# A change to a kernel

A Trainium2 kernel in raw Bass. Each change is traced through the code before it is run; then its result is given, and at the end why.

## The inputs

From the reference program:

~~~python
D_MODEL = 1024
BATCH = 1
SEQ = 256
DEPTH = 1
N_META = 16
GDN_HEADS = 8
GDN_DK = 128
GDN_DV = 128
CONV_WIDTH = 4
CHUNK = 64
ATT_HEADS = 8
ATT_KV_HEADS = 2
ATT_HD = 128
ATT_GROUP = ATT_HEADS // ATT_KV_HEADS
IDX_HEADS = 8
IDX_HD = 64
TOPK_MAX = 256
Q_BLOCK = 128
ROPE_THETA = 10000.0
D_FF = 4 * D_MODEL
EPS = 1e-6
GDN_QK_W = GDN_HEADS * GDN_DK
GDN_V_W = GDN_HEADS * GDN_DV
ATT_Q_W = ATT_HEADS * ATT_HD
ATT_KV_W = ATT_KV_HEADS * ATT_HD
SPLITS = (GDN_QK_W, GDN_QK_W, GDN_V_W, GDN_V_W, GDN_HEADS, GDN_HEADS,
          ATT_Q_W, ATT_KV_W, ATT_KV_W, IDX_HEADS * IDX_HD, IDX_HD, IDX_HEADS,
          D_MODEL, D_MODEL)
N_IN = sum(SPLITS)
GRID_W = 64
CTX_LEN = 256
N_HEADS = 8
HEAD_DIM = D_MODEL // 16
QK_W = N_HEADS * 2 * HEAD_DIM
V_W = N_HEADS * 2 * HEAD_DIM
ATTN_SCALE = HEAD_DIM ** -0.5
ROT_FREQS = HEAD_DIM // 4
ROPE_BASE = 10000.0
LAMBDA_STD = 0.1
F_GROUPS = 4
F_GROUP_DIM = D_MODEL // 8
F_W = F_GROUPS * F_GROUP_DIM
Q_OFF = 0
K_OFF = Q_OFF + QK_W
def setup_inputs(seed=0):
    out = dict(first_inputs(seed))
    for name, value in second_inputs(seed + 1).items():
        if name != "x":
            out[name + "_2"] = value
    return out
def setup_inputs(seed=0):
    import zlib
    import numpy as np
    out = dict(_drawn_inputs(seed))
    spreads = {}
    factors = {'gdn_norm': 3.819,
     'post_mix_norm': 3.606,
     'pre_mlp_norm': 4.044,
     'post_mlp_norm': 4.626,
     'ctx_2': 3.254,
     'b_mod_2': 4.923,
     'norm1_g_2': 8.0,
     'norm2_g_2': 8.0,
     'lam_q1_2': 64.0,
     'lam_k1_2': 8.0,
     'lam_q2_2': 8.0,
     'lam_k2_2': 7.838,
     'subln_g_2': 44.262,
     'b_router_group_2': 8.0,
     'b_router_expert_2': 25.706,
     'final_g_2': 23.389}
    for name, (base, spread) in spreads.items():
        noise = np.random.default_rng([zlib.crc32(name.encode()), seed]).standard_normal(out[name].shape)
        drawn = base * np.exp(spread * noise) if base else spread * noise
        out[name] = __import__('jax').numpy.asarray(drawn.astype(out[name].dtype))
    for name, factor in factors.items():
        out[name] = (out[name] * factor).astype(out[name].dtype)
    return out
~~~

## The kernel

This version passes the check below. Parts that the changes do not touch are left out, as marked.

~~~python
import math
from contextlib import ExitStack
import concourse.bass as bass
import numpy as np
from concourse import mybir
D = 1024
KT = D // 128
META = 16
SEQ = 256
T = META + SEQ
H = 8
CH = 128
# ... lines 13 to 35 left out
MOD_TILES = 6 * D // 128
MOD_UNITS = MOD_TILES // 2
MOD_SLOTS = 4
MOD_GROUPS = [(0, 3), (3, 5), (5, 8), (8, 13), (13, 18)] + [(u, u + 1) for u in range(18, 24)]
MOD_GROUP = max(b - a for a, b in MOD_GROUPS)
MOD_AT = {u: g for g, (a, b) in enumerate(MOD_GROUPS) for u in range(a, b)}
QUAD = 32
def _layout(widths):
    at, out = 0, {}
    for name, w in widths:
        out[name] = (at, w)
        at += w
    return out, at
C1, C1_W = _layout([("ident", 128), ("row_sum", 2 * MOD_GROUP), ("upper", 128), ("rot_att", 128), ("rot_idx", 128),
                    ("cos_att", T), ("sin_att", T), ("cos_idx", T), ("sin_idx", T),
                    ("meta_upper", 128), ("meta_last", 128), ("levels", LEVELS * 128),
                    ("causal", NCH * T), ("head_rows", H)])
C2, C2_W = _layout([("earlier", 128), ("iota", CAP), ("rot_ax", 128), ("cos_ax", SEQ), ("sin_ax", SEQ), ("dft_d", 256),
                    ("dft_n", 4 * SEQ)])
SM, SM_W = _layout([("g_pre_mix", KT), ("g_post_mix", KT), ("g_pre_mlp", KT), ("g_post_mlp", KT),
                    ("g_n1", KT), ("g_n2", KT), ("g_final", KT), ("conv", 24 * 4), ("gdn_norm", 1),
                    ("subln", 1), ("b_mod", MOD_TILES), ("c", KT * 2), ("dt_bias", H), ("a_log", H),
                    ("b_router", 20)])
C2_AT = C1["upper"][0]
WS, WS_W = _layout([("gba", KT * 16), ("ik", KT * 128), ("iw", KT * 8)])
def weight_order():
    order = [("gk", u) for u in range(4)] + [("gq", u) for u in range(4)] + [("gv", u) for u in range(4)]
    order += [("mod", u) for u in range(5)]
    order += [("gz", 0), ("gz", 1)] + [("mod", u) for u in range(5, 8)] + [("gz", 2), ("gz", 3)]
    order += [("aq", u) for u in range(4)] + [("ak", 0)]
    order += [("iq", u) for u in range(2)]
    for u in range(4):
        order += [("gate_a", u), ("bg", u)]
    for u in range(4):
        order += [("gate_b", u), ("bd", u)]
    order += [("wo", u) for u in range(4)]
    order += [("mod", u) for u in range(8, 11)] + [("up", 0)] + [("mod", u) for u in range(11, 13)]
    order += [("up", u) for u in range(1, 16)]
    order += [("down", u) for u in range(16)]
    order += [("mod", u) for u in range(13, 18)] + [("k2", 0)]
    order += [("q2", u) for u in range(4)] + [("k2", u) for u in range(1, 4)] + [("v2", u) for u in range(4)]
    order += [("f2", u) for u in range(2)]
    for half in range(2):
        if half == 0:
            order += [("gate2a", 0)] + [("mod", u) for u in range(18, 22)] + [("gate2a", 1), ("gate2f", 0), ("ao", 0), ("ao", 1)]
        else:
            for u in (2, 3):
                order += [("gate2a", u), ("ao", u)]
        for u in (2 * half, 2 * half + 1):
            order += ([("gate2f", u)] if u else []) + ([("mod", 22 + u)] if u < 2 else [])
        order += [("fo", half)]
    order += [("wo2", u) for u in range(4)]
    for pair in range(PAIRS):
        order += [("e_up", 8 * pair + 4 * j + q) for q in range(4) for j in range(2)]
        order += [("e_down", 4 * pair + 2 * j + q) for q in range(2) for j in range(2)]
    return order
def stream_order(used):
    order = list(used)
    for units, before in (((("up", 0), ("up", 1)), ("mod", 11)), ((("k2", 0), ("q2", 0)), ("mod", 16)), ((("gate2a", 1),), ("mod", 18))):
        for unit in units:
            order.remove(unit)
            order.insert(order.index(before), unit)
    return order
USED = weight_order()
ORDER = stream_order(USED) + [("av", 0)]
CONV_UNITS = 12
SPLIT_KINDS = ("gk", "gq", "gv", "gz", "aq", "ak", "iq", "gate_a", "bg", "gate_b", "bd", "wo", "up", "down", "q2", "k2", "v2", "f2", "gate2a", "ao", "gate2f", "fo", "wo2")
FILLERS = (("gz", 0), ("gz", 1))
PLAIN_UNITS = (("gk", 0),) + FILLERS
CONV_SPLIT = CONV_UNITS - 1
SPLIT_UNITS = [unit for unit in USED if unit[0] in SPLIT_KINDS and unit not in PLAIN_UNITS]
SPLIT = {unit: d for d, unit in enumerate(SPLIT_UNITS)}
FIRST_EXPERT = ORDER.index(("e_up", 0))
BASE, REST = divmod(FIRST_EXPERT, SLOTS)
MORE = 12
EXPERT_SLOTS = SLOTS + MORE
EARLY, MIDDLE, LATE = [3, 4], [2] + list(range(5, MORE)), [1, 0]
AHEAD = EARLY + MIDDLE
MAX_EXTRA = 2 * SEQ // CAP
SINGLE_UNITS = EXPERT_UNITS // 2
# ... lines 116 to 121 stand in the diff
        self.eng, self.sem, self.n = eng, sem, 0
    def __call__(self, ins):
        self.n += 1
        ins.then_inc(self.sem, 1)
    def settle(self):
        self.eng.wait_ge(self.sem, self.n)
class Banks:
    def __init__(self, full, free):
        self.full, self.free = full, free
        self.turn, self.filled, self.freed = 0, [0] * 8, [0] * 8
        self.at, self.full_when, self.free_when = {}, {}, {}
    def take(self, name, drains, bank=None):
        if bank is None:
            bank = self.turn % 8
            self.turn += 1
        before = self.freed[bank]
        self.freed[bank] += drains
        self.at[name] = bank
        self.free_when[name] = self.freed[bank]
        return bank, before
    def fill(self, name):
        bank = self.at[name]
        self.filled[bank] += 1
        self.full_when[name] = (self.full[bank], self.filled[bank])
        return self.full[bank]
def build(nc, stream, h_in, ctx_in, c1_in, c2_in, sm_in, ws_in, wr_in, lam_in, out):
    f32 = mybir.dt.float32
    ALU, ACT, AX = mybir.AluOpType, mybir.ActivationFunctionType, mybir.AxisListType.X
    mul, add, sub = ALU.mult, ALU.add, ALU.subtract
    top = ExitStack()
    with top:
        def sb(stack, name, *shape):
            return stack.enter_context(nc.sbuf_tensor(name, list(shape), f32))
        def sbr(stack, name, *shape):
            return stack.enter_context(nc.sbuf_tensor(name, list(shape), mybir.dt.float32r))
        def sem(name):
            return top.enter_context(nc.semaphore(name))
        _before_ring = sb(top, "before_ring", 128, RING_LEAD)
        with ExitStack() as same:
            ring_low = sbr(same, "ring_low", 128, SLOTS, KT * UNIT_COLS)
        ring = sb(top, "ring", 128, SLOTS, KT * UNIT_COLS)
        _behind_ring = sb(top, "behind_ring", 128, 64 - RING_LEAD)
        with ExitStack() as same:
            c1_rounded = sbr(same, "c1_rounded", 128, C1_W)
        c1 = sb(top, "c1", 128, C1_W)
        sm = sb(top, "sm", 128, SM_W)
        hT = sb(top, "hT", 128, KT, SEQ)
        modT = sb(top, "modT", 128, MOD_TILES, 2)
        silu_c = sb(top, "silu_c", 128, KT, QUAD + 2 * MOD_GROUP - 2)
        with ExitStack() as same:
            yb_low = sbr(same, "yb_low", 128, D)
        mod_rows = sb(top, "mod_rows", 128, MOD_SLOTS, UNIT_COLS)
        a1 = sb(top, "a1", 128, KT, 2)
        a2 = sb(top, "a2", 128, KT)
        with ExitStack() as same:
            beats = sb(same, "beats", 128, 10, 4, 8)
        rB = sb(top, "rB", 128, T)
        root = sb(top, "root", 128, T)
        lam = sb(top, "lam", 128, 8)
        gate_slot = sb(top, "gate_slot", 128, 1)
        warm = sb(top, "warm", 128, 1)
        halves = sb(top, "halves", 128, 6)
        wr = sb(top, "wr", 128, KT, 20)
        def cst(name, rows=128):
            a, w = C1[name]
            return c1[0:rows, a:a + w]
        def small(name):
            a, w = SM[name]
            return sm[:, a:a + w]
        ident, upper = cst("ident"), cst("upper")
        ones, eps = sb(top, "ones", 128, 128)[:, :], sb(top, "eps", 128, 1)[:, :]
        dense = ExitStack()
        with ExitStack() as same:
            masked = sb(same, "masked", 128, 2, 512)
            prod = sb(same, "prod", 128, 2, 512)
            inv = sb(same, "inv", 128, NSYS, 128)
# ... lines 198 to 207 stand in the diff
                low = sb(same, "low", 128, NSYS, 128)
            with ExitStack() as same:
                y_gdn_low = sbr(same, "y_gdn_low", 128, H, SEQ)
            y_gdn = sb(mixer, "y_gdn", 128, H, SEQ)
            av = sb(mixer, "av", 128, 3, KV_HEADS * 128)
            ik = sb(mixer, "ik", 128, T)
# ... lines 214 to 221 stand in the diff
                v_beta = sb(m, "v_beta", 128, NSYS, 128)
                attn = sb(m, "attn", 128, NSYS, 128)
                k_tail = sb(m, "k_tail", 128, NSYS, 128)
                invT = sb(m, "invT", 128, NSYS, 128)
                state = sb(m, "state", 128, 2, H * 128)
                scr = sb(m, "scr", 128, 2, 1024)
                metas = sb(m, "metas", 128, 10, 128)
                mcol = sb(m, "mcol", 128, 4)
# ... lines 230 to 244 stand in the diff
                work = sb(m, "work", 128, 2, T)
                best = sb(m, "best", 128, 8)
                bias = sb(m, "bias", 128, NCH, T)
                lmask = sb(m, "lmask", 128, 2, T)
                prob = sb(m, "prob", 128, 2, T)
# ... lines 250 to 256 stand in the diff
        with ExitStack() as m:
            ctxT = sb(m, "ctxT", 128, KT, CTX)
            with ExitStack() as early:
                _first = sb(early, "before_sq_first", 128, (FT - KT) * 2 * SEQ)
                sq_first = sb(early, "sq_first", 128, KT, SEQ)
                mix_first = sb(early, "mix_first", 128, KT, SEQ)
            up = sbr(m, "up", 128, FT, 2, SEQ)
            with ExitStack() as outer:
                mix = sb(outer, "mix", 128, KT, SEQ)
                sq = sb(outer, "sq", 128, KT, SEQ)
            nMs = sbr(m, "nMs", 128, KT, 2, SEQ)
            hidden_now = sb(m, "hidden_now", 128, 2, 512)
            sq_ctx = sb(m, "sq_ctx", 128, KT, CTX)
            ctx_root = sq_ctx[:, 0, :]
        with ExitStack() as m:
            with ExitStack() as same:
                sq_x1 = sb(same, "sq_x1", 128, KT, SEQ)
            q2 = sb(m, "q2", 128, H, SEQ)
            with ExitStack() as same:
                with ExitStack() as also:
                    merged2_low = sbr(also, "merged2_low", 128, KT, SEQ)
                merged2 = sb(same, "merged2", 128, KT, SEQ)
                merged2_high = sbr(same, "merged2_high", 128, KT, SEQ)
                heads_high = sbr(same, "heads_high", 128, H, SEQ)
                sq_heads = sb(same, "sq_heads", 128, KT, SEQ)
            k2 = sb(m, "k2", 128, H, CTX + SEQ)
            v2 = sb(m, "v2", 128, 4, D)
            f2 = sb(m, "f2", 128, 4, SEQ)
            zdft = sb(m, "zdft", 128, 4, 2, 256)
            aT = sb(m, "aT", 128, 2, 512)
            four_high = sbr(m, "four_high", 128, 4, SEQ)
            four_low = sbr(m, "four_low", 128, 4, SEQ)
            with ExitStack() as same:
                sq1 = sb(same, "sq1", 128, KT, SEQ)
            with ExitStack() as same:
                heads_low = sbr(same, "heads_low", 128, H, SEQ)
            heads = sb(m, "heads", 128, H, SEQ)
            rot3 = sb(m, "rot3", 128, 2, 512)
            stat2 = sb(m, "stat2", 128, 2, 8)
            _stagger_hcl = sb(m, "stagger_hcl", 128, STAGGER)
            with ExitStack() as same:
                _lat = sb(same, "before_esc", 128, 2, KT, SEQ)
                esc = sb(same, "esc", 128, 2, 2, 512)
                gate2 = sb(same, "gate2", 128, 4, 512)
            with ExitStack() as same:
                hcl_plain = sb(same, "hcl_plain", 128, 4, KT, SEQ)
            hcl = sbr(m, "hcl", 128, 4, KT, SEQ)
        dense.close()
        with ExitStack() as m:
            with ExitStack() as same:
                h2tok_low = sbr(same, "h2tok_low", 128, 2, D)
            h2tok = sb(m, "h2tok", 128, 2, D)
            mix2 = h2tok[:, :, :].rearrange("p a (b n) -> p (a b) n", n=SEQ)
            slot_of = sb(m, "slot_of", 128, 2, 2)
            gate_of = sb(m, "gate_of", 128, 2, 2)
            shift = sb(m, "shift", 128, 1)
            with ExitStack() as same:
                pick_first = sb(same, "pick_first", 128, 2, 2 * CAP)
            pick = sbr(m, "pick", 128, 2, 4 * CAP)
            pick_again = sb(m, "pick_again", 128, 2, 2 * CAP)
            spread = sbr(m, "spread", 128, SEQ)
            xs = sb(m, "xs", 128, KT, 4 * CAP)
            with ExitStack() as same:
                cut = sb(same, "cut", 128, 3, N_EXP - 1, MAX_EXTRA)
            with ExitStack() as same:
                yb_high = sbr(same, "yb_high", 128, D)
            yb = sb(m, "yb", 128, D)
            sg = sb(m, "sg", 128, EH)
            hid_rows = sb(m, "hid_rows", 128, EH)
            hid = sb(m, "hid", 128, 4, 2 * CAP)
            unit_step = sb(m, "unit_step", 128, N_EXP)
            plan = m.enter_context(nc.sbuf_tensor("plan", [128, 2 * MAX_EXTRA + 1], mybir.dt.int32))
            used_words = (KT * SEQ + 9 + 6 * 2 * CAP + SEQ + KT * 4 * CAP + D + 2 * EH + 4 * 2 * CAP
                          + N_EXP + 2 * MAX_EXTRA + 1)
            _under_merged2 = sb(m, "under_merged2", 128, 2 * KT * UNIT_COLS + 2 * KT * SEQ + STAGGER + 16 - 272 - used_words)
            more = sb(m, "more", 128, MORE, KT * UNIT_COLS)
        c2 = c1[:, C2_AT:C2_AT + C2_W]
        h2_at = C2_AT + C2["rot_ax"][0]
        h2 = c1[:, h2_at:h2_at + KT * SEQ].rearrange("p (k n) -> p k n", n=SEQ)
        sq2 = h2
# ... lines 337 to 400 left out
        def emptied(eng, name, but=0):
# ... lines 402 to 435 left out
        mix_sq = sem("mix_sq")
# ... lines 437 to 497 left out
        def conv_dst(t):
            kind, j = CONV_TILES[t]
            return {"gk": kc, "gv": vc, "gq": qc}[kind][:, j, :]
# ... lines 501 to 539 left out
        def _(pe):
# ... lines 541 to 647 left out
            for t in range(0, 24, 2):
# ... lines 649 to 653 left out
                else:
                    split_tiles(kind, u, lambda k: nT_high[:, k, :], lambda k: nT_rest[:, k, :], T, names,
# ... lines 656 to 660 left out
            for g, (a, m) in enumerate(AV_TILES):
                dst = take(("avgba", g), 2)
                done(("avgba", g), group(dst[0:m, 0:UNIT_COLS + 24], [(nT[:, k, a:a + m], beside[:, k, :]) for k in range(KT)]))
# ... lines 664 to 668 left out
            done("ik", group(dst[:, 0:T], [(ik_weights[:, k, :], nT[:, k, :]) for k in range(KT)]))
# ... lines 670 to 723 left out
            for h in range(H):
# ... lines 725 to 731 left out
                for ci in range(NCH):
                    k_c, q_c = chunk(kc, h, ci), chunk(qc, h, ci)
# ... lines 734 to 742 left out
            def quarter(u, q):
# ... lines 744 to 747 left out
                for k in range(half * KT // 2, (half + 1) * KT // 2):
                    last = nc.tensor.matmul(dst[:, j * SEQ:(j + 1) * SEQ], by_k(s)[:, k, j * 128:(j + 1) * 128], nT[:, k, META:T],
# ... lines 750 to 801 left out
            for ci in range(NCH):
# ... lines 803 to 816 left out
                for hg in range(2):
# ... lines 818 to 825 left out
                    for j in range(4):
                        h = hg * 4 + j
                        last = group(dst[:, j * 128:(j + 1) * 128],
                                     [(state[:, ci, h * 128:(h + 1) * 128], chunk(qc, h, ci)),
# ... lines 830 to 836 left out
            for u in range(2, 4):
                split_tiles("gz", u, tokens(nT_high), tokens(nT_low), SEQ, [("gz", u)])
# ... lines 839 to 850 left out
            for u in range(4):
                split_tiles("aq", u, tokens(nT_high), tokens(nT_low), SEQ, [("aq", u)])
                if u:
                    rope(u)
            split_tiles("ak", 0, whole(nT_high), whole(nT_low), T, [("ak", 0), ("ak", 1)])
            rope(4)
            split_tiles("iq", 0, tokens(nT_high), tokens(nT_low), SEQ, [("iq", 0)])
            rope(5)
            rope(6)
            split_tiles("iq", 1, tokens(nT_high), tokens(nT_low), SEQ, [("iq", 1)])
            rope(7)
            def first_gate(u, halfway=lambda: None):
                split_tiles("gate_a", u, tokens(nT_high), tokens(nT_low), SEQ, [("gate_a", u)], halfway=halfway)
# ... lines 864 to 870 left out
            for u in range(4):
                if u:
                    first_gate(u)
                split_tiles("bg", u, whole(y_gdn_high), whole(y_gdn_low), SEQ, [("bg", u)],
# ... lines 875 to 894 left out
            def second_gate(u):
                split_tiles("gate_b", u, tokens(nT_high), tokens(nT_low), SEQ, [("gate_b", u)])
# ... lines 897 to 911 left out
            for u in range(4):
                split_tiles("wo", u, whole(merged_high), whole(merged_low), SEQ, [("wo", u)],
# ... lines 914 to 1304 left out
        def _(sp):
            for i in range(4):
                sp.dma_start(qc[:, 2 * i:2 * i + 2, :], h_in[:, 2 * i:2 * i + 2, :]).then_inc(h_loaded[i], 16)
# ... lines 1308 to 1340 left out
        def _(pool):
# ... lines 1342 to 1355 left out
            for n, (l, g) in enumerate(LEVEL_ITEMS[:-4]):
                if n == 2:
                    for h in range(H):
# ... lines 1359 to 1361 left out
                        nc.gpsimd.tensor_tensor(qc[:, h, META:T], qc[:, h, META:T], scr[:, h % 2, 256:512], mul).then_inc(gpsimd_product, 1)
# ... lines 1363 to 1403 left out
        def _(act):
# ... lines 1405 to 1431 left out
            for i in range(4):
                act.wait_ge(h_loaded[i], 16)
                A(vc[:, 2 * i:2 * i + 2, :], qc[:, 2 * i:2 * i + 2, :], ACT.Square).then_inc(in_sq, 1)
# ... lines 1435 to 1438 left out
            for k in range(KT):
                act.wait_ge(nT_ready, k + 1)
                A(nT_high[:, k, :], nT[:, k, :], ACT.Copy).then_inc(nT_high_ready, 1)
            highs(2)
            def l2_square(i):
                act.wait_ge(gpsimd_product, L2_READS[i] + 1)
                src = kc[:, i, :] if i < H else qc[:, 2 * (i - H):2 * (i - H) + 2, META:T]
# ... lines 1446 to 1837 left out
        def _(dve):
# ... lines 1839 to 1870 left out
            for k in range(KT):
                dve.wait_ge(h_loaded[k // 2], 16)
                TS(gained[:, k, :], qc[:, k, :], small("g_pre_mix")[:, k:k + 1], None, mul).then_inc(gained_ready, 1)
            inv_rms("ss_in", T)
            for k in range(KT):
                STT(nT[:, k, :], qc[:, k, :], small("g_pre_mix")[:, k:k + 1], rB[:, 0:T], mul, mul).then_inc(nT_ready, 1)
            dve.wait_ge(sig_ready, 1)
            TT(silu_c[:, :, 2 * MOD_GROUP - 2:2 * MOD_GROUP], small("c").rearrange("p (k n) -> p k n", n=2), a1[:, :, :], mul).then_inc(tri_ready, 1)
            for k in range(KT):
                dve.wait_ge(nT_high_ready, k + 1)
                TT(nT_rest[:, k, :], nT[:, k, :], nT_high[:, k, :], sub).then_inc(nT_rest_ready, 1)
# ... lines 1882 to 1907 left out
            for j in range(4):
                dve.wait_ge(l2_ready, 5 + j)
                q = qc[:, 2 * j:2 * j + 2, META:T]
# ... lines 1911 to 2051 left out
            for n in range(META_LEVELS, len(LEVEL_ITEMS)):
                update_inverse(n)
                if n == 10:
                    dve.wait_ge(*unit_done("gz", 1))
                    TT(nT_low[:, :, :], nT[:, :, :], nT_high[:, :, :], sub).then_inc(nT_low_ready, 1)
# ... lines 2057 to 2087 left out
            def finish_y(j):
# ... lines 2089 to 2095 left out
                step(CP(y_gdn_high[:, 2 * j:2 * j + 2, :], yj))
                step.settle()
                TT(y_gdn_low[:, 2 * j:2 * j + 2, :], yj, y_gdn_high[:, 2 * j:2 * j + 2, :], sub).then_inc(y_ready, 1)
# ... lines 2099 to 2192 left out
            for u in range(4):
# ... lines 2194 to 2203 left out
                step(CP(merged_high[:, 2 * u:2 * u + 2, :], block))
                step.settle()
                TT(merged_low[:, 2 * u:2 * u + 2, :], block, merged_high[:, 2 * u:2 * u + 2, :], sub).then_inc(merged_ready, 1)
# ... lines 2207 to 2708 left out
~~~

## The check

Each version is built for the chip and then run in the instruction-level simulator with its race detector on. The run must end, and the outputs must be finite and agree with the reference within bounds. A version can fail by a data race, a semaphore race, a deadlock, NaN or inf, wrong values, a read of memory that it has not written, or a refusal by the build. The simulator fills memory that was never written with NaN and refuses most reads of bytes that still belong to an earlier tile.

## Change 1, to the kernel above

~~~diff
--- before.py
+++ after.py
@@ -116,6 +116,8 @@
 assert EXPERT_SLOTS >= EXPERT_UNITS and len(EARLY) + len(MIDDLE) <= EXPERT_UNITS
 STAGGER = 48
 RING_LEAD = 24
+PITCH = 320
+HALF_LINE = 32
 BESIDE = KT * (UNIT_COLS + 24)
 class Steps:
     def __init__(self, eng, sem):
@@ -198,10 +200,12 @@
         w_high = sbr(dense, "w_high", 128, 2, KT * UNIT_COLS)
         _stagger = sb(dense, "stagger", 128, STAGGER)
         with ExitStack() as mixer:
+            _before_nT = sb(mixer, "before_nT", 128, 48)
             with ExitStack() as same:
-                nT_low = sbr(same, "nT_low", 128, KT, T)
-            nT = sb(mixer, "nT", 128, KT, T)
-            nT_high = sbr(mixer, "nT_high", 128, KT, T)
+                nT_low = sbr(same, "nT_low", 128, KT, PITCH)[:, :, 0:T]
+            nT = sb(mixer, "nT", 128, KT, PITCH)[:, :, 0:T]
+            nT_high = sbr(mixer, "nT_high", 128, KT, PITCH)[:, :, 0:T]
+            _behind_nT = sb(mixer, "behind_nT", 128, 16)
             with ExitStack() as same:
                 nT_rest = sbr(same, "nT_rest", 128, KT, T)
             with ExitStack() as same:
@@ -214,8 +218,8 @@
             iw = sb(mixer, "iw", 128, NCH, H)
             with ExitStack() as m:
                 kc = sb(m, "kc", 128, H, T)
+                qc = sb(m, "qc", 128, H, T)
                 vc = sb(m, "vc", 128, H, T)
-                qc = sb(m, "qc", 128, H, T)
                 with ExitStack() as same:
                     sums = sb(same, "sums", 128, H * T + 4 * 512)
                     beside = sb(same, "beside", 128, KT, UNIT_COLS + 24)
@@ -230,15 +234,17 @@
                 egl = sb(m, "egl", 128, NSYS)
                 tok = sb(m, "tok", 128, 8, 24)
             with ExitStack() as m:
+                _before_merged = sb(m, "before_merged", 128, HALF_LINE)
                 with ExitStack() as same:
                     merged_low = sbr(same, "merged_low", 128, KT, SEQ)
                 merged = sb(m, "merged", 128, KT, SEQ)
+                _before_merged_high = sb(m, "before_merged_high", 128, 4 * HALF_LINE)
+                with ExitStack() as same:
+                    merged_high = sbr(same, "merged_high", 128, KT, SEQ)
+                y_gdn_high = sbr(m, "y_gdn_high", 128, H, SEQ)
                 gate = sb(m, "gate", 128, 2, 512)
                 iq = sb(m, "iq", 128, 4, SEQ)
                 relu = sb(m, "relu", 128, 2, T)
-                with ExitStack() as same:
-                    merged_high = sbr(same, "merged_high", 128, KT, SEQ)
-                y_gdn_high = sbr(m, "y_gdn_high", 128, H, SEQ)
                 rot1 = sb(m, "rot1", 128, 512)
                 rot2 = sb(m, "rot2", 128, 512)
                 score = sb(m, "score", 128, NCH, T)
@@ -250,7 +256,9 @@
                 probT = sb(m, "probT", 128, 2, 3 * 128)
                 stat = sb(m, "stat", 128, 2, 4)
                 _stagger_dsa = sb(m, "stagger_dsa", 128, STAGGER)
+                _before_y_dsa_low = sb(m, "before_y_dsa_low", 128, HALF_LINE)
                 y_dsa_low = sbr(m, "y_dsa_low", 128, H, SEQ)
+                _behind_y_dsa_low = sb(m, "behind_y_dsa_low", 128, HALF_LINE)
                 aq = sb(m, "aq", 128, H, SEQ)
                 ak = sb(m, "ak", 128, KV_HEADS, T)
                 y_dsa_high = sbr(m, "y_dsa_high", 128, H, SEQ)
~~~

### Trace

1. The diff, hunk by hunk.
 - Hunk 1 adds `PITCH = 320` and `HALF_LINE = 32`.
 - Hunk 2 puts a 48-word filler before `nT`. It gives `nT_low`, `nT` and `nT_high` rows of 320 words, seen through `[:, :, 0:T]`, and adds a 16-word filler behind.
 - Hunk 3 swaps the addresses of `vc` and `qc`.
 - Hunk 4 adds fillers of 32 and 128 words around `merged`, and moves `merged_high` and `y_gdn_high` ahead of `gate`, `iq`, `relu`.
 - Hunk 5 adds 32-word fillers on both sides of `y_dsa_low`.
 No instruction, wait, semaphore or PSUM bank changes. The questions are shape, space and which buffers now share bytes.

2. The padded views. T is 16+256 = 272 and each row is 320. Are any pad words (272..319) read? `nT[:, :, 0:T]` is 8 rows of 272 at pitch 320. `STT(nT[:, k, :], qc[:, k, :], ... rB[:, 0:T]` writes 272 for k = 0, 4 and 7 alike. `A(nT_high[:, k, :], nT[:, k, :], ACT.Copy)` copies 272. `TT(nT_low[:, :, :], nT[:, :, :], nT_high[:, :, :], sub)` is partition plus two free dims [320, 8], [1, 272], within the 4-D pattern form. Matmuls take `nT[:, k, a:a + m]` and `nT[:, k, META:T]`, which end at 272 at the latest. The row step stays inside the partition, within the allocation of 2560 words. The pad is never read.

3. Names that were tensors are now access patterns. Is indexing one again supported? `small("g_pre_mix")[:, k:k + 1]` already indexes a slice of `sm`, and `cst` slices are used likewise. Indexing works the same way, so every printed use is legal. Uses in omitted lines cannot be read.

4. Aliasing of `nT_low` on `nT`. Both are allocated after `before_nT` with KT*320 words, the first released before the second, so they start at the same word with the same pitch. The subtraction is elementwise in place at identical addresses, as it was at pitch 272. `nT_rest` is dense (2176 words) and starts where `y_gdn` starts; it covers `y_gdn` (2048) and 128 words of `av`, the same relation at any base.

5. Offsets, in words from the start of `mixer`, with NCH = 2, KV_HEADS = 2, NSYS = 16. Old: inner stack at 2176+2176+2048+768+272+16 = 7456. New: 48+2560+2560+16+2048+768+272+16 = 8288, a shift of 832.

6. Space. The GDN stack is 3*2176 + 4*2048 + 2048 + 2048 + 1280 + 4 + 16 + 192 = 20308, so it ends at about 28600 (about 27770 before). With `w_high` at 4096 words (UNIT_COLS 256, consistent with `gate` holding 512 for a unit's two tiles) plus 48, that is about 32740 from the dense base. The expert stack there reaches `_under_merged2` sum 4096+4096+48+16-272 = 7984, plus 12*2048, about 32560. The peak grows by less than 200 words, under 800 bytes. SLOTS and LEVELS are in omitted lines, so the absolute total cannot be formed. With SLOTS 6 and LEVELS 7 taken as trial values, the remaining base is about 7993+12288, total about 53,050 words, about 212,200 bytes, under the about 208 KiB that the Trainium skill's SBUF page gives as usable. Nothing shows a refusal, though the margin is thin.

7. The attention stack over the GDN stack, relative to the inner base. GDN new: kc 0..2176, qc ..4352, vc ..6528, v_beta ..8576, attn ..10624, k_tail ..12672, invT ..14720, state ..16768, scr ..18816. Attention new: merged 32..2080, y_gdn_high 2208..4256, gate ..5280, iq ..6304, relu ..6848, rot1 ..7360, rot2 ..7872, score ..8416, y_dsa_low 11456..13504, aq 13536..15584, ak ..16128, y_dsa_high ..18176.

8. `y_gdn_high` is an early write, from `finish_y(j)`. Can it hit a `qc` head still being read by `chunk(qc, h, ci)`? Head h lies at 2176+272h. j=0 writes 2208..2720: heads 0 and 1. j=1 writes 2720..3232: heads 2 and 3. j=2 writes 3232..3744: heads 3, 4, 5. j=3 writes 3744..4256: heads 5, 6, 7. With `hg` groups of four heads, the first two pairs touch only heads of hg=0, and the last two come after hg=1. In the old layout j=1 wrote 5152..5664, reaching head 4 at 5440, and j=3 reached v_beta. The swap keeps `y_gdn_high` on `qc` with milder demands.

9. `gate` moved from kc tail and vc to the last 96 words of qc (head 7) and vc. Its double [2, 512] shape fits `gate_a`/`gate_b`, whose matmuls follow the `ci` loop on TensorE; the Trainium skill's TensorE page says matmuls complete in program order, so a write that waits for that matmul follows the head-7 read. Whether `gz` 0 or 1 ever use it lies in omitted lines.

10. The rest of that overlay. `iq` stays on vc; `relu` moves from vc/qc to vc/v_beta, whose readers must precede its write. rot1, rot2 and score stay on v_beta, y_dsa_low on k_tail/invT, aq on invT/state, ak on state, y_dsa_high on state/scr. The same pairs of buffers meet, shifted by at most a few hundred words.

11. `merged_high` and `y_gdn_high` still share a start, because the first is released before the second. `merged_low` and `merged` likewise, now 32 words later. The `step.settle()` between copy and subtraction is unchanged.

12. The MLP stack over the mixer, absolute. ctxT 0..2048 lies on the filler and `nT` (48..2608) only; before, on `nT` only. sq_first 14336..16384 now meets iq (13568..14592), relu, rot1, rot2, score; mix_first 16384..18432 meets score, work, best, bias, lmask and 88 words of prob. Could they be written while those are alive? They hold results of `wo`, which needs `merged`, which needs `bd`, which needs the attention output made from score, bias and prob. Every reader is upstream by data. Neither covers merged (8320..10368) nor merged_high (10496..12544), which `wo` reads.

13. sq_ctx 23552..25600 was on y_dsa_high (23360..25408); it now meets aq's tail, ak and y_dsa_high from 24416. The old overlap already needed the `bd` reads finished, and the aq and ak matmuls precede `bd` on TensorE. hidden_now now lies on aq alone, less than before. nMs meets prob, probT, stat, y_dsa_low and aq, all consumed before `wo`.

14. Weighing. All moves are address changes with aliases kept in pairs. The riskiest new access is `CP(y_gdn_high[:, 2 * j:2 * j + 2, :], yj)` over `qc`, closed by the wait for `yss` in `finish_y(j)`, whose matmuls follow the `ci` loop on TensorE. Remaining doubt sits with the unseen space total and early users of `gate`. The forecast is a pass.

Verdict before the run: it passes the check (chance of passing: 88 in 100).

### Result

The version passed the check. It also gave the right result on a Trainium2 chip.

## Why change 1 passed

A near version failed with a data race:

~~~text
RaceCondition: Single-core race (core 0)
READ(merged_high) without proper synchronization with prior op WRITE(sq_first) which is Activation instruction #328, but this READ is only synchronized with Activation instructions through #326.
Prior Instruction I-10073 : ACT Activation wait:S[unit_used5]>=8 out=[dt.float32@sq_first_set:[[2048, 128], [1, 512]]] in=[dt.float32@bank0_set:[[512, 128], [1, 512]], 0, 1, 0] func=ActivationFunctionType.Square  update:S[mix_sq]++1
[cut]
~~~

From that version to this one:

~~~diff
--- before.py
+++ after.py
@@ -219,6 +219,6 @@
             with ExitStack() as m:
                 kc = sb(m, "kc", 128, H, T)
+                qc = sb(m, "qc", 128, H, T)
                 vc = sb(m, "vc", 128, H, T)
-                qc = sb(m, "qc", 128, H, T)
                 with ExitStack() as same:
                     sums = sb(same, "sums", 128, H * T + 4 * 512)
@@ -239,11 +239,11 @@
                     merged_low = sbr(same, "merged_low", 128, KT, SEQ)
                 merged = sb(m, "merged", 128, KT, SEQ)
+                _before_merged_high = sb(m, "before_merged_high", 128, 4 * HALF_LINE)
+                with ExitStack() as same:
+                    merged_high = sbr(same, "merged_high", 128, KT, SEQ)
+                y_gdn_high = sbr(m, "y_gdn_high", 128, H, SEQ)
                 gate = sb(m, "gate", 128, 2, 512)
                 iq = sb(m, "iq", 128, 4, SEQ)
                 relu = sb(m, "relu", 128, 2, T)
-                _before_merged_high = sb(m, "before_merged_high", 128, HALF_LINE)
-                with ExitStack() as same:
-                    merged_high = sbr(same, "merged_high", 128, KT, SEQ)
-                y_gdn_high = sbr(m, "y_gdn_high", 128, H, SEQ)
                 rot1 = sb(m, "rot1", 128, 512)
                 rot2 = sb(m, "rot2", 128, 512)
~~~

The riskiest place was `merged_high` against `sq_first`. In the near version `merged_high` came after `gate`, `iq`, `relu` and a 32-word filler. Counted in words from the start of the mixer, it began at 8288+4704 = 12992 and ended at 15040. `sq_first` covers 14336 to 16384 in every version (2048 for `ctxT` plus 12288 of filler, taking FT as 32 from the sixteen two-tile `up` units). The overlap was 704 words: the end of tile 5 and all of tiles 6 and 7.

The message names that pair: a Square writing `sq_first` from bank 0, and a read of `merged_high` ordered only through Activation #326, not #328. The reader is likely a later `wo` matmul, because `split_tiles("wo", u, whole(merged_high), whole(merged_low), SEQ, ...` reads every tile for each unit.

The version that passed places `merged_high` right behind `_before_merged_high = sb(m, "before_merged_high", 128, 4 * HALF_LINE)`, at 10496 to 12544, which is 1792 words below `sq_first`. In the original kernel it ended at 14144, 192 words clear. The near version's net move of 896 words used that gap up.

The rule is from the message: a write and a read of the same bytes need an ordering.

The trace in hindsight. Step 12 decided it: "Neither covers merged (8320..10368) nor merged_high (10496..12544), which `wo` reads". Those ranges recount correctly, and they are what the near version violated.

Step 10 is false in "The same pairs of buffers meet": `relu` (6304..6848) now meets `v_beta` where it met `qc`, and `gate` now meets the last 96 words of `qc` where it met 128 words of `kc`.

Step 8's "the last two come after hg=1" rests on left-out waits, as does step 10's order for the `v_beta` readers. Step 6's total uses guessed SLOTS and LEVELS; its growth of less than 200 words recounts.

The run settles the doubts about space and about early users of `gate`; the correct chip run agrees.

To carry over. When padding or reordering moves stacked SBUF buffers, recompute each buffer's absolute range against the next phase's buffers, above all an operand that later matmuls still read while that phase's first results are being written.
